# A change to a kernel

A Trainium2 kernel in raw Bass. Each change is traced through the code before it is run; then its result is given, and at the end why.

## The inputs

From the reference program:

~~~python
D_MODEL = 2048
BATCH = 1
SEQ = 256
DEPTH = 1
CHUNK = 64
D_MIX = D_MODEL
D_LRU = D_MIX // 2
D_POOL = D_MIX - D_LRU
LRU_HEADS = 16
LRU_HEAD_DIM = D_LRU // LRU_HEADS
CONV_WIDTH = 4
LRU_C = 8.0
POOL_WINDOWS = (2, 4, 8, 16)
POOL_GROUPS = len(POOL_WINDOWS)
POOL_GROUP_DIM = D_POOL // POOL_GROUPS
D_FF = ((8 * D_MODEL + 3 * 256 - 1) // (3 * 256)) * 256
N_MOD = 6
EPS = 1e-6
N_HEADS_MLA = 8
Q_LORA_RANK = 512
KV_LORA_RANK = 512
QK_NOPE_DIM = 128
QK_ROPE_DIM = 64
QK_HEAD_DIM = QK_NOPE_DIM + QK_ROPE_DIM
V_HEAD_DIM = 128
MLA_WIDTH = N_HEADS_MLA * V_HEAD_DIM
N_HEADS_SB = 8
SB_HEAD_DIM = 128
SB_WIDTH = N_HEADS_SB * SB_HEAD_DIM
D_FF_2 = -(-8 * D_MODEL // (3 * 256)) * 256
D_IN = Q_LORA_RANK + KV_LORA_RANK + QK_ROPE_DIM + 3 * SB_WIDTH + 2 * D_MODEL
Q_BLOCK = 128
ROPE_THETA = 10000.0
_drawn_inputs = setup_inputs
def setup_inputs(seed=0):
    out = dict(first_inputs(seed))
    for name, value in second_inputs(seed + 1).items():
        if name != "x":
            out[name + "_2"] = value
    return out
def setup_inputs(seed=0):
    import zlib
    import numpy as np
    out = dict(_drawn_inputs(seed))
    spreads = {}
    factors = {'g_norm_mix': 3.612,
     'b_conv': 4.468,
     'b_rg_a': 8.0,
     'b_rg_i': 8.0,
     'ls_pool': 2.705,
     'g_norm_ffn': 3.661,
     'g_norm1_2': 7.178,
     'g_norm2_2': 4.204,
     'g_q_latent_2': 8.0,
     'g_kv_latent_2': 8.0,
     'g_q_head_2': 8.0,
     'g_k_head_2': 8.0}
    for name, (base, spread) in spreads.items():
        noise = np.random.default_rng([zlib.crc32(name.encode()), seed]).standard_normal(out[name].shape)
        drawn = base * np.exp(spread * noise) if base else spread * noise
        out[name] = __import__('jax').numpy.asarray(drawn.astype(out[name].dtype))
    for name, factor in factors.items():
        out[name] = (out[name] * factor).astype(out[name].dtype)
    return out
~~~

## The kernel

This version passes the check below. Parts that the changes do not touch are left out, as marked.

~~~python
import numpy as np
from contextlib import ExitStack
import concourse.bass as bass
from concourse import mybir
F32 = mybir.dt.float32
F32R = mybir.dt.float32r
I32 = mybir.dt.int32
ALU = mybir.AluOpType
ACT = mybir.ActivationFunctionType
AX_X = mybir.AxisListType.X
T = 256
D = 2048
P = 128
KT = D // P
D_FF = 5632
LRU = 1024
HEADS = 8
EPS = 1e-6
# ... lines 19 to 25 stand in the diff
COL = {}
_at = 0
for _name, _n in PARAMS:
    COL[_name] = _at
    _at += _n
assert _at <= 512
PERM, TRI, EVEN, ODD, SB_ONE, SB_NEG, MLA_NEG, FREQ, SIGN, N_CONST = 0, 128, 256, 384, 512, 896, 1280, 1664, 1665, 1792
IDENT, ONES, INV, N_BASE = 0, 128, 256, 320
U_WIN1, U_WOUT1, U_FFN1, U_WIN2, U_KPE, U_GATES, U_LAT, U_PROJ, U_WOUT2, U_FFN2 = 0, 24, 40, 172, 204, 205, 237, 244, 260, 276
N_UNITS = 408
A_FFN1, B_FFN1, C_FFN1 = 3 + 2 + 2 * NF, 3 + 2, 2 * NF
A_WIN2, B_WIN2 = A_FFN1 + 8, B_FFN1 + 8
LAT = [("A", 8), ("B", 12), ("C", 16), ("A", 0), ("B", 4), ("C", 20), ("A", 24)]
A_LAT, B_LAT, C_LAT = A_WIN2 + 3, B_WIN2 + 2, C_FFN1 + 1 + 2
A_PROJ, B_PROJ, C_PROJ = A_LAT + 2, B_LAT + 2, C_LAT + 4
A_END, C_END = A_PROJ + 2 + 2 * NF, C_PROJ + 2 * NF
Q_WIN1, Q_WOUT1, Q_FFN1, Q_WIN2, Q_LAT, Q_PROJ_B, Q_PROJ_A, Q_WOUT2, Q_FFN2 = 0, 4, 8, 12, 16, 18, 20, 22, 26
class Count:
    def __init__(self):
        self.at, self.start, self.per, self.turn = 0, 0, 0, None
    def enter(self, turn, per):
        self.start, self.per, self.turn = self.at, per, turn
    def leave(self, turns):
        assert self.at - self.start == self.per, (self.at - self.start, self.per)
        self.at, self.per = self.start + self.per * turns, 0
# ... lines 51 to 56 left out
class Counts:
    def __init__(self):
        self.unit, self.sub = Count(), Count()
        self.A, self.B, self.C = Count(), Count(), Count()
        self.ada, self.ada_group = Count(), Count()
        self.gate, self.hid = Count(), Count()
        self.quad, self.chain = Count(), Count()
        self.all = dict(unit=self.unit, sub=self.sub, A=self.A, B=self.B, C=self.C, ada=self.ada,
                        ada_group=self.ada_group, gate=self.gate, hid=self.hid, quad=self.quad, chain=self.chain)
    def enter(self, turn, **per):
        for name, count in self.all.items():
            count.enter(turn, per.get(name, 0))
    def leave(self, turns):
# ... lines 70 to 76 stand in the diff
        def place(name, shape, dt=F32):
            n = 4
            for s in shape[1:]:
                n *= s
            t = nc.alloc_sbuf_tensor_at(name, shape, dt, offset=here[0])
            here[0] += n
            return t
        arena = here[0]
        R = place("R", [P, 88, T])
        end = here[0]
        here[0] = arena
        HID = place("HID", [P, 4, 2 * T], F32R)
        here[0] = end
        X = place("X", [P, KT, T])
        H = place("H", [P, KT, 2 * T], F32R)
        YF = place("YF", [P, KT, T])
        RAW = [place(f"RAW{i}", [P, 4, COLS]) for i in range(4)]
        WHI = [place(f"WHI{i}", [P, 2, COLS], F32R) for i in range(2)]
        WLO = [place(f"WLO{i}", [P, 2, COLS], F32R) for i in range(2)]
        PRM = place("PRM", [P, 512])
        MOD = place("MOD", [P, 192])
        BASE = place("BASE", [P, N_BASE])
        RS = place("RS", [P, T])
        CA = place("CA", [P, 32])
        MC = place("MC", [P, 16])
        SM = place("SM", [P, 32])
        rf = R[:, :, :].rearrange("p a b -> p (a b)")
        yf = YF[:, :, :].rearrange("p a b -> p (a b)")
        ident, ones = BASE[:, IDENT:IDENT + P], BASE[:, ONES:ONES + P]
        tiles = lambda a, n: rf[:, a * T:(a + n) * T]
# ... lines 107 to 112 stand in the diff
        PS = [ctx.enter_context(nc.psum_tensor(f"PS{i}", [P, 2, 512], F32)) for i in range(4)]
        PAIR = dict(A=PS[0], B=PS[1], C=PS[2])
# ... lines 115 to 121 stand in the diff
        sem = lambda n: ctx.enter_context(nc.semaphore(n))
        raw_in = [sem(f"raw_in{i}") for i in range(4)]
        hi_done, lo_done, pe_sub = sem("hi_done"), sem("lo_done"), sem("pe_sub")
        free = {p: sem(f"free_{p}") for p in "ABC"}
        ada_in = [sem(f"ada_in{i}") for i in range(4)]
# ... lines 127 to 136 stand in the diff
        conv_step, lam_done, c8_done, rg_mm, rg_sig, a_done, tanh_done, gelu_done, m2_done, root_done = (
            sem(n) for n in ("conv_step", "lam_done", "c8_done", "rg_mm", "rg_sig", "a_done", "tanh_done",
                             "gelu_done", "m2_done", "root_done"))
        pooled, pool_mm, pool_ev = sem("pooled"), sem("pool_mm"), sem("pool_ev")
        lat_sq, lat_ss, lat_ms, lat_rt, lat_ev, ang_done, trig_done = (
            sem(n) for n in ("lat_sq", "lat_ss", "lat_ms", "lat_rt", "lat_ev", "ang_done", "trig_done"))
        z_mm, z_dve, z_act, sp_done, u_mm, w_dve, a_act, y_mm, y_ev = (
            sem(n) for n in ("z_mm", "z_dve", "z_act", "sp_done", "u_mm", "w_dve", "a_act", "y_mm", "y_ev"))
        hd_sq, hd_ss, hd_ms, hd_rt, rope_in, rope_swap, hd_scaled = (
            sem(n) for n in ("hd_sq", "hd_ss", "hd_ms", "hd_rt", "rope_in", "rope_swap", "hd_scaled"))
        s_mm, s_dve, p_act, p_dve, pt_mm, pt_ev, o_mm, o_ev = (
            sem(n) for n in ("s_mm", "s_dve", "p_act", "p_dve", "pt_mm", "pt_ev", "o_mm", "o_ev"))
        s_out = sem("s_out")
# ... lines 150 to 152 left out
        def _(sp):
            c = Counts()
            def slot_free():
                if c.unit.at >= 4:
                    sp.wait_ge(lo_done, c.unit.value(-3, times=2))
                c.unit.at += 1
                return (c.unit.at - 1) % 4
            def load(w, k, col):
                slot = slot_free()
                sp.dma_start(RAW[slot][:, :, :], w[:, bass.ds(k, 4), bass.ds(col, COLS)]).then_inc(raw_in[slot], 16)
            def group(w, col, kq=4):
                for q in range(kq):
                    load(w, 4 * q, col)
            def ffn(wg, gcol, wu, ucol, wd):
                def gate_up(i):
                    group(wg, gcol + i * COLS)
                    group(wu, ucol + i * COLS)
                def down(i):
                    for n in range(4):
                        load(wd, i * 4, n * COLS)
                gate_up(0)
                gate_up(1)
                down(0)
                with sp.Fori(2, NF) as i:
                    c.enter(i - 2, unit=12)
                    gate_up(i)
# ... lines 179 to 193 stand in the diff
            group(w_in2, 0)
            group(w_in2, 512)
            OFF = 2 * 512 + 64
            with sp.Fori(0, 3) as i:
                c.enter(i, unit=8)
                group(w_in2, OFF + i * 1024)
                group(w_in2, OFF + 512 + i * 1024)
            c.leave(3)
            slot = slot_free()
            dst = RAW[slot][:, :, :].rearrange("p a (b n) -> p (a b) n", n=P)
            for half in (0, 64):
                sp.dma_start(dst[:, :, half:half + 64], w_in2[:, :, 1024:1088]).then_inc(raw_in[slot], 16)
# ... lines 206 to 232 left out
            assert c.unit.at == N_UNITS
            for tb in range(2):
                sp.wait_ge(x_in, 12 + 4 * tb)
                sp.dma_start(out[tb * P:(tb + 1) * P, :], yf[:, tb * D:(tb + 1) * D]).then_inc(s_out, 16)
            sp.wait_ge(s_out, 32)
        EXTRA = {U_KPE: 1, **{U_LAT + n: 3 for n in range(7)}}
        def landed(eng, c):
            n = c.unit.at
            extra = sum(v for u, v in EXTRA.items() if u % 4 == n % 4 and u <= n)
            eng.wait_ge(raw_in[n % 4], c.unit.value(0, times=16, over=4) + 16 * (1 + extra))
# ... lines 243 to 249 stand in the diff
                        pool.wait_ge(ada_op, c.ada.value(-3))
# ... lines 251 to 256 stand in the diff
                pool.wait_ge(pool_chain, c.chain.value())
            for g in range(4):
                ada(0, g * ADA_COLS)
            step(pool.memset(tiles(48, 8), 0.0))
            for n, w in enumerate((rg_a, rg_i)):
                dst = tiles(48 + 4 * n, 4).rearrange("p (t j) -> p t j", j=P)
                for half in range(2):
# ... lines 264 to 278 stand in the diff
                    dst, s = sums[level % 2], 1 << level
                    step(pool.tensor_copy(dst[:, :, 0:s], cur[:, :, 0:s]))
                    step(pool.tensor_tensor(dst[:, :, s:T], cur[:, :, s:T], cur[:, :, 0:T - s], ALU.add))
                    cur = dst
                inv = BASE[:, INV + 16 * g:INV + 16 * g + w]
                for a in range(2):
                    step(pool.tensor_tensor(cur[:, a, 0:w], cur[:, a, 0:w], inv, ALU.mult))
# ... lines 286 to 291 stand in the diff
                c.enter(i, ada=KT)
                ada(1, i * ADA_COLS)
            c.leave(12)
            pool.wait_ge(ada_op, c.ada.value())
            pool.dma_start(CON, att_const).then_inc(con_in, 16)
            pool.dma_start(tiles(73, 1).bitcast(I32), positions.to_broadcast([P, T])).then_inc(pos_in, 16)
        @block.scalar
        def _(act):
            c = Counts()
            def step(ins):
                c.chain.at += 1
                ins.then_inc(act_chain, 1)
                act.wait_ge(act_chain, c.chain.value())
            def hi(n=1):
                for _ in range(n):
                    j, slot = c.sub.at % 2, c.unit.at % 4
                    if j == 0:
                        landed(act, c)
                    if c.sub.at >= 2:
                        act.wait_ge(pe_sub, c.sub.value(-1))
                    nc.scalar.activation(WHI[j][:, :, :], RAW[slot][:, 2 * j:2 * j + 2, :], ACT.Copy)\
                        .then_inc(hi_done, 1)
                    c.sub.at += 1
                    c.unit.at += j
            def copy_out(pair, dst, func=ACT.Copy):
                act.wait_ge(pe_sub, c.sub.value(-2))
                nc.scalar.activation(dst, flat(pair), func).then_inc(free[pair], 1)
            def split(waits, src=YF, first=0):
                for q, (s, v) in enumerate(waits, first):
# ... lines 321 to 323 left out
            def norm(k, ready, value):
# ... lines 325 to 329 left out
                nc.scalar.activation(RS[:, :], RS[:, :], ACT.Sqrt).then_inc(rt_ready, 1)
            def win_body(tile, skip=0, before=ACT.Copy, func=ACT.Copy):
                at = lambda n: rf[:, bass.ds((tile + n) * T, 4 * T)]
                for s in range(skip, 16):
                    hi()
                    if s == 1:
                        copy_out("B", at(-4), before)
                    if s == 9:
                        copy_out("A", at(0), func)
            def ffn():
                def gate():
                    act.wait_ge(pe_sub, c.sub.value(-2))
                    if c.gate.at:
                        act.wait_ge(hid_lo, c.gate.value())
                    nc.scalar.activation(G, flat("A"), ACT.Silu).then_inc(gate_done, 1)
# ... lines 345 to 358 left out
                body()
                with act.Fori(2, NF) as i:
                    c.enter(i - 2, unit=12, sub=24, hid=1, gate=1)
                    body()
                c.leave(NF - 2)
                hi(2)
                hidden()
                hi(6)
            for block_at, r, n, c0, c1, src in rows_src:
# ... lines 368 to 376 stand in the diff
            for s in range(2, 16):
# ... lines 378 to 414 stand in the diff
            hi(2)
            norm(1, free["B"], 5)
            split([(yf_quad, 7 + q) for q in range(4)])
            ffn()
            hi(2)
            norm(2, x_done, 1)
# ... lines 421 to 425 left out
                    copy_out("A", tiles(0, 4))
# ... lines 427 to 430 left out
            for s in range(16):
                hi()
                if s == 1:
                    copy_out("B", tiles(20, 4))
# ... lines 435 to 439 left out
                    copy_out("A", tiles(24, 4))
                if s == 11:
                    act.wait_ge(lat_ms, 1)
                    nc.scalar.activation(YF[:, 8:10, :], YF[:, 8:10, :], ACT.Sqrt).then_inc(lat_rt, 1)
            hi(2)
            copy_out("B", tiles(28, 4))
            for hp in range(4):
                for s in range(16):
                    hi()
                    if s == 1 and hp == 0:
                        act.wait_ge(pe_sub, c.sub.value(-2))
                        nc.scalar.activation(KPE, PAIR["C"][:, 0, 0:T], ACT.Copy).then_inc(free["C"], 1)
                    if s == 1 and hp:
                        copy_out("B", tiles(8 * hp + 28, 4), ACT.Sigmoid)
                    if s == 4:
# ... lines 455 to 457 left out
                        nc.scalar.activation(tiles(81, 3), tiles(81, 3), ACT.Ln, bias=1.0).then_inc(z_act, 1)
                    if s == 9:
                        copy_out("A", tiles(8 * hp + 32, 4), ACT.Sigmoid)
                        act.wait_ge(w_dve, hp + 1)
                        nc.scalar.activation(tiles(81, 3), tiles(84, 3), ACT.Exp).then_inc(a_act, 1)
# ... lines 463 to 471 left out
            copy_out("B", tiles(60, 4), ACT.Sigmoid)
# ... lines 473 to 478 left out
            act.wait_ge(free["A"], A_LAT)
            act.wait_ge(free["B"], B_LAT)
            act.wait_ge(free["C"], C_LAT)
            nc.scalar.activation(tiles(77, 1), KPE, ACT.Square).then_inc(hd_sq, 1)
            for hp in range(4):
# ... lines 484 to 489 left out
                nc.scalar.activation(tiles(73, 4), tiles(73, 4), ACT.Sqrt).then_inc(hd_rt, 1)
# ... lines 491 to 500 left out
                nc.scalar.activation(SC, PAIR["B"][:, :, 0:384], ACT.Copy).then_inc(pt_ev, 1)
                act.wait_ge(o_mm, hp + 1)
                nc.scalar.activation(yf[:, 2 * hp * T:(2 * hp + 2) * T], MISC, ACT.Copy).then_inc(o_ev, 1)
# ... lines 504 to 514 left out
        def _(dve):
            c = Counts()
            def step(ins):
                c.chain.at += 1
                ins.then_inc(dve_chain, 1)
                dve.wait_ge(dve_chain, c.chain.value())
            def lo(n=1):
                for _ in range(n):
                    j, slot = c.sub.at % 2, c.unit.at % 4
                    dve.wait_ge(hi_done, c.sub.value(1))
                    nc.vector.tensor_tensor(WLO[j][:, :, :], RAW[slot][:, 2 * j:2 * j + 2, :],
                                            WHI[j][:, :, :].bitcast(F32), ALU.subtract).then_inc(lo_done, 1)
                    c.sub.at += 1
                    c.unit.at += j
            def ada(kt, layer):
                slot = c.ada.at % 4
                dve.wait_ge(ada_in[slot], c.ada.value(4, times=16, over=4))
                scalar = CA[:, 16 * layer + kt:16 * layer + kt + 1]
                if kt == 0:
                    if c.ada_group.at:
                        dve.wait_ge(ada_red, c.ada_group.value())
                    ins = nc.vector.tensor_scalar(ACC, ADA[slot], scalar, None, ALU.mult)
                else:
                    dve.wait_ge(ada_op, c.ada.value())
                    ins = nc.vector.scalar_tensor_tensor(ACC, ADA[slot], scalar, ACC, ALU.mult, ALU.add)
                ins.then_inc(ada_op, 1)
                c.ada.at += 1
            def ada_beside(layer, s, subs):
                for kt in range(KT):
                    if ADA_AFTER[subs][kt] == s:
                        ada(kt, layer)
                if s == subs - 1:
                    ada_end()
            def ada_end():
                dve.wait_ge(ada_red, c.ada_group.value(1))
                at = c.ada_group.value(0, times=8)
                nc.vector.tensor_tensor(MOD[:, bass.ds(at, 8)], SMALL[:, 0:8], PRM[:, bass.ds(at, 8)], ALU.add)\
                    .then_inc(ada_bias, 1)
                c.ada_group.at += 1
            def split(n_quads=4, src=YF, first=0):
                for q in range(first, first + n_quads):
                    c.quad.at += 1
                    dve.wait_ge(h_hi, c.quad.value())
                    nc.vector.tensor_tensor(H[:, 4 * q:4 * q + 4, T:2 * T], src[:, 4 * q:4 * q + 4, :],
                                            H[:, 4 * q:4 * q + 4, 0:T].bitcast(F32), ALU.subtract).then_inc(h_quad, 1)
            def root(k):
                dve.wait_ge(ssq_ready, k + 1)
                nc.vector.tensor_scalar(RS[:, :], MISC[:, 0:T], 1.0 / D, EPS, ALU.mult, ALU.add).then_inc(ms_ready, 1)
                dve.wait_ge(rt_ready, k + 1)
                step(nc.vector.reciprocal(RS[:, :], RS[:, :]))
            def modulated(k, gain, shift, scale, groups):
                dve.wait_ge(ada_bias, groups)
# ... lines 567 to 578 left out
            def residual(pair, g, gate):
                dve.wait_ge(pe_sub, c.sub.value(-2))
# ... lines 581 to 584 left out
                ins.then_inc(free[pair], 1)
            def win_body(layer=None, skip=0):
                for s in range(16):
                    if s >= skip:
                        lo()
                    if layer is not None:
                        ada_beside(layer, s, 16)
            def ffn(with_ada, gate):
                def product():
                    dve.wait_ge(pe_sub, c.sub.value(-2))
                    dve.wait_ge(gate_done, c.hid.value(1))
                    nc.vector.tensor_tensor(G, flat("B"), G, ALU.mult).then_inc(up_done, 1)
                def hidden():
                    dve.wait_ge(hid_hi, c.hid.value(1))
                    nc.vector.tensor_tensor(HID[:, :, T:2 * T], G.rearrange("p (a b) -> p a b", a=4),
                                            HID[:, :, 0:T].bitcast(F32), ALU.subtract).then_inc(hid_lo, 1)
                    c.hid.at += 1
                def add_down(n):
                    dve.wait_ge(pe_sub, c.sub.value(-2))
                    pair, part = "AC"[n % 2], yf[:, n * 1024:(n + 1) * 1024]
                    nc.vector.tensor_tensor(part, flat(pair), part, ALU.add).then_inc(free[pair], 1)
# ... lines 606 to 630 left out
                for s in range(2, 8):
                    lo()
                    if s in (3, 5, 7):
                        add_down((s - 3) // 2)
            def ffn_end(gate, a_free, c_free, groups):
                part = yf[:, 3 * 1024:4 * 1024]
                nc.vector.tensor_tensor(part, flat("C"), part, ALU.add).then_inc(free["C"], 1)
                dve.wait_ge(free["A"], a_free)
                dve.wait_ge(free["C"], c_free)
                dve.wait_ge(ada_bias, groups)
                for t in range(KT):
                    nc.vector.scalar_tensor_tensor(X[:, t, :], YF[:, t, :], MOD[:, gate + t:gate + t + 1],
                                                   X[:, t, :], ALU.mult, ALU.add).then_inc(x_step, 1)
            nc.vector.memset(PRAW[:, 3, :], 0.0).then_inc(praw_zero, 1)
            dve.wait_ge(prm_t, 1)
            nc.vector.tensor_copy(PRM[:, :], MISC).then_inc(prm_ready, 1)
            for n in range(8):
                dve.wait_ge(x_turned, n + 1)
                nc.vector.tensor_copy(X[:, 2 * n:2 * n + 2, :].rearrange("p a b -> p (a b)"),
                                      PS[n // 2 % 2][:, n % 2, :]).then_inc(x_in, 1)
            dve.wait_ge(cact, 1)
            dve.wait_ge(prm_ready, 1)
            dve.wait_ge(x_in, 8)
            for g in range(4):
                for kt in range(KT):
                    ada(kt, 0)
                if g == 3:
                    lo(2)
                ada_end()
# ... lines 660 to 695 stand in the diff
                ins = nc.vector.tensor_tensor_scan(R[:, 24 + t, :], R[:, t, :], R[:, 40 + t, :], 0.0, ALU.mult, ALU.add)
            step(ins)
            dve.wait_ge(gelu_done, 1)
            for q in range(2):
                nc.vector.tensor_tensor(YF[:, 4 * q:4 * q + 4, :], R[:, 24 + 4 * q:28 + 4 * q, :],
                                        R[:, 8 + 4 * q:12 + 4 * q, :], ALU.mult).then_inc(yf_quad, 1)
            split()
            dve.wait_ge(ada_bias, 6)
# ... lines 704 to 717 left out
            dve.wait_ge(pe_sub, c.sub.value(-2))
            ffn_end(mod_at(0, 5), A_FFN1, C_FFN1, 12)
            dve.wait_ge(x_step, KT)
            nc.vector.tensor_copy(SM[:, 16:17], X[:, 0, 0:1]).then_inc(x_done, 1)
# ... lines 722 to 735 left out
            for s in range(16):
                lo()
                ada_beside(1, s, 16)
                if s == 8:
                    dve.wait_ge(lat_ss, 2)
                    nc.vector.tensor_scalar(YF[:, 8:10, :], MISC.rearrange("p (a b) -> p a b", a=2), 1.0 / 512, EPS,
                                            ALU.mult, ALU.add).then_inc(lat_ms, 1)
# ... lines 743 to 758 left out
            def angle(n):
                if n == 0:
                    dve.wait_ge(con_in, 16)
                    dve.wait_ge(pos_in, 16)
# ... lines 763 to 775 left out
            for hp in range(4):
                for s in range(16):
                    lo()
                    if s == 2:
                        dve.wait_ge(z_mm, hp + 1)
                        step(nc.vector.scalar_tensor_tensor(three(78), PAIR["C"][:, :, 0:384], 128 ** -0.5,
                                                            both(SB_ONE), ALU.mult, ALU.mult))
                        nc.vector.tensor_tensor(three(78), three(78), both(SB_NEG), ALU.add).then_inc(z_dve, 1)
# ... lines 784 to 806 left out
                nc.vector.tensor_tensor(tiles(48 + 4 * g, 4), flat("C"), tiles(48 + 4 * g, 4), ALU.mult)\
                    .then_inc(free["C"], 1)
            col = lambda name: PRM[:, COL[name]:COL[name] + 1]
# ... lines 810 to 812 left out
                nc.vector.tensor_scalar(tiles(73, 4), flat("C"), 1.0 / 192, EPS, ALU.mult, ALU.add).then_inc(hd_ms, 1)
# ... lines 814 to 838 left out
                step(nc.vector.scalar_tensor_tensor(SC, PAIR["A"][:, :, 0:384], 192 ** -0.5, both(MLA_NEG), ALU.mult,
                                                    ALU.add))
# ... lines 841 to 856 left out
            def merge_a(g):
# ... lines 858 to 861 left out
                nc.vector.tensor_tensor(yf[:, 4 * g * T:4 * (g + 1) * T], ga, tiles(48 + 4 * g, 4), ALU.add)\
                    .then_inc(free[pair], 1)
# ... lines 864 to 886 left out
            for n in range(8):
                dve.wait_ge(x_turned, 8 + n + 1)
                nc.vector.tensor_copy(yf[:, n * 512:(n + 1) * 512], PS[n // 2 % 2][:, n % 2, :]).then_inc(x_in, 1)
        @block.tensor
        def _(pe):
            c = Counts()
            def mm(o, a, b, start, stop=False):
                return nc.tensor.matmul(o, a, b, start=start, stop=stop, skip_group_check=True)
            def sub(pair, src, k0, first, last, kind="W", counted=True):
                j, used, o = c.sub.at % 2, c.all[pair], PAIR[pair]
                pe.wait_ge(lo_done, c.sub.value(1))
                if first and used.at:
                    pe.wait_ge(free[pair], used.value())
# ... lines 900 to 922 left out
            def group(pair, src=H, k0=0, units=4, kind="W", quads=None, ada_after=None, counted=True, then={}):
                for s in range(2 * units):
                    if quads is not None and s % 2 == 0:
                        pe.wait_ge(h_quad, quads + s // 2 + 1)
                    sub(pair, src, k0 + 2 * s, s == 0, s == 2 * units - 1, kind, counted)
                    if s == ada_after:
                        ada_sum()
                    if s in then:
                        then[s]()
            def ada_sum():
                pe.wait_ge(ada_op, c.ada_group.value(1, times=KT))
                if c.ada_group.at:
                    pe.wait_ge(ada_bias, c.ada_group.value())
# ... lines 936 to 945 left out
            def ffn(quads, with_ada):
# ... lines 947 to 961 left out
                up(ada_after=5 if with_ada else None)
                gate()
                up()
                down(ada_24)
                with pe.Fori(2, NF) as i:
                    c.enter(i - 2, sub=24, A=2, C=2, hid=1, gate=1, ada_group=int(with_ada))
                    gate()
                    up()
                    down(ada_24)
# ... lines 971 to 976 stand in the diff
                ins = nc.tensor.transpose(MISC[:, n * P:(n + 1) * P], PRAW[:, n, :], ident)
            ins.then_inc(prm_t, 1)
            pe.wait_ge(x_rows, 32)
            for n in range(8):
                if n >= 4:
                    pe.wait_ge(x_in, n - 3)
                for k in range(2):
                    for tb in range(2):
                        at = tb * D + (2 * n + k) * P
                        ins = nc.tensor.transpose(PS[n // 2 % 2][:, n % 2, (2 * k + tb) * P:(2 * k + tb + 1) * P],
                                                  yf[:, at:at + P], ident)
                ins.then_inc(x_turned, 1)
            square_sum(0)
            for g in range(4):
# ... lines 991 to 1018 stand in the diff
            for g in range(4):
                group("AB"[g % 2], quads=Q_WOUT1 if g == 0 else None, ada_after=5 if g < 3 else None)
            square_sum(1)
            ffn(Q_FFN1, True)
            square_sum(2)
            square_sum(3)
            group("A", quads=Q_WIN2)
            group("B")
            with pe.Fori(0, 2) as i:
# ... lines 1028 to 1043 left out
            def logits(hp):
                if hp == 0:
                    pe.wait_ge(con_in, 16)
                    pe.wait_ge(free["C"], C_FFN1 + 1)
# ... lines 1048 to 1054 left out
            def tails(hp):
                pe.wait_ge(sp_done, hp + 1)
                if hp == 0:
                    pe.wait_ge(ada_bias, 24)
# ... lines 1059 to 1078 left out
            pe.wait_ge(free["A"], A_LAT)
            pe.wait_ge(free["B"], B_LAT)
            pe.wait_ge(free["C"], C_LAT)
            pe.wait_ge(y_ev, 4)
            for hp in range(4):
                pe.wait_ge(hd_sq, 1 + 3 * (hp + 1))
                pe.wait_ge(free["C"], C_LAT + hp)
# ... lines 1086 to 1090 left out
                if hp == 0:
                    pe.wait_ge(rope_in, 1)
                    mm(SMALL[:, 0:T], CON[:, PERM:PERM + P], KPE, True, True).then_inc(rope_swap, 1)
                pe.wait_ge(rope_in, hp + 2)
                mm(SMALL[:, T:2 * T], CON[:, PERM:PERM + P], R[:, 16 + hp, :], True, True).then_inc(rope_swap, 1)
# ... lines 1096 to 1114 left out
                        ins = nc.tensor.transpose(PAIR["B"][:, a, n], SC[:, a, n], ident)
# ... lines 1116 to 1135 left out
            pe.wait_ge(x_step, 2 * KT)
            for n in range(8):
                if n >= 4:
                    pe.wait_ge(x_in, 8 + n - 3)
# ... lines 1140 to 1142 left out
                ins.then_inc(x_turned, 1)
def kernel(**inputs):
# ... lines 1145 to 1148 left out
    def dram(name, a):
        a = np.ascontiguousarray(a)
        arrays[f"in_{name}"] = a
        return nc.dram_tensor(f"in_{name}", a.shape, mybir.dt.from_np(a.dtype), kind="ExternalInput").ap()
    ktiles = lambda name: dram(name, np.asarray(inputs[name]).reshape(np.shape(inputs[name])[-2:]))\
        .rearrange("(k p) n -> p k n", p=P)
    weights = [ktiles(n) for n in ("w_in", "w_out", "w_ffn_gate", "w_ffn_up", "w_ffn_down", "w_in_2", "w_uq_2",
                                   "w_ukv_2", "w_proj_mla_2", "w_proj_sb_2", "w_out_2", "w_ffn_in_2",
                                   "w_ffn_out_2")]
    ada_w = [ktiles("w_ada"), ktiles("w_ada_2")]
    rows_src = []
    for name, n in PARAMS:
        source = {"q_rope": "g_q_head_2", "k_rope": "g_k_head_2"}.get(name, name)
# ... lines 1162 to 1171 left out
        else:
            at, parts = COL[name], ((0, 64), (64, 128)) if "rope" in name else ((0, 128),)
            for c0, c1 in parts:
                first = 128 if "rope" in name else 0
                rows_src.append((at // P, at % P, 1, c0, c1, a[:, first:first + c1 - c0]))
    gates = [dram(n, np.asarray(inputs[n])[0]).rearrange("(t e) i j -> e i t j", e=2) for n in ("w_rg_a", "w_rg_i")]
    w_pool = dram("w_pool", np.asarray(inputs["w_pool"])[0]).rearrange("g (k p) n -> p (g k) n", p=P)
# ... lines 1179 to 1185 left out
    row, col = i[:, None], i[None, :]
    con = np.zeros((P, N_CONST), np.float32)
    con[:, PERM:PERM + P] = (row // 32 ^ 1 == col // 32) & (row % 32 == col % 32)
    con[:, TRI:TRI + P] = row >= col
    con[:, EVEN:EVEN + P] = row < 64
    con[:, ODD:ODD + P] = row >= 64
    one = np.ones((P, 3 * P), np.float32)
    one[:, 0:P] = one[:, 2 * P:] = row < col
    con[:, SB_ONE:SB_ONE + 3 * P] = one
    con[:, SB_NEG:SB_NEG + 3 * P] = (one - 1) * np.float32(1e30)
    for at in (0, 2 * P):
        con[:, MLA_NEG + at:MLA_NEG + at + P] = np.where(col <= row, 0, -1e30)
# ... lines 1198 to 1204 stand in the diff
~~~

## The check

Each version is built for the chip and then run in the instruction-level simulator with its race detector on. The run must end, and the outputs must be finite and agree with the reference within bounds. A version can fail by a data race, a semaphore race, a deadlock, NaN or inf, wrong values, a read of memory that it has not written, or a refusal by the build. The simulator fills memory that was never written with NaN and refuses most reads of bytes that still belong to an earlier tile. The race detector takes semaphore waits and drains, with what follows from them, as order. Queue order serves between TensorE's matmuls and transposes, except in the row-tile case below; on another engine it does not order a compute instruction's write after an earlier compute instruction's read, whatever the distance. It also counts as data races, when nothing orders them, two engines on one PSUM bank and 32-partition quadrant, reads included; two matmuls from different row tiles of one tiling mode into one bank and quadrant; and two Pool instructions in which different Q7 cores both read or both write the same 16 partitions, the cores being counted from each operand's start partition. A wait on an engine's compute instruction covers its earlier compute instructions. Most reads of SBUF or PSUM bytes last written under another tensor's name are refused, padding included.

## Change 1, to the kernel above

~~~diff
--- before.py
+++ after.py
@@ -19,7 +19,7 @@
 COLS = 512
 ADA_COLS = 1024
 NF = D_FF // COLS
-PARAMS = [("b_ada", 96), ("b_ada_2", 96), ("c", 16), ("c_2", 16), ("g_norm_mix", 16), ("g_norm_ffn", 16),
+PARAMS = [("b_ada", 96), ("b_ada_2", 96), ("g_norm_mix", 16), ("g_norm_ffn", 16),
           ("g_norm_final", 16), ("g_norm1_2", 16), ("g_norm2_2", 16), ("w_conv", 32), ("b_conv", 8),
           ("b_rg_a", 8), ("b_rg_i", 8), ("lru_lambda", 8), ("ls_pool", 8), ("g_q_latent_2", 4),
           ("g_kv_latent_2", 4), ("g_q_head_2", 1), ("g_k_head_2", 1), ("q_rope", 1), ("k_rope", 1)]
@@ -70,7 +70,7 @@
         for count in self.all.values():
             count.leave(turns)
 ADA_AFTER = {n: [k * last // 15 for k in range(KT)] for n, last in ((16, 12), (24, 19), (8, 4))}
-def build(nc, x, positions, rows_src, weights, ada_w, base_const, att_const, rg_a, rg_i, w_pool, out):
+def build(nc, x, c_rows, positions, rows_src, weights, ada_w, base_const, att_const, rg_a, rg_i, w_pool, out):
     w_in, w_out, w_gate, w_up, w_down, w_in2, w_uq, w_ukv, w_pa, w_pb, w_out2, w_ffin2, w_ffout2 = weights
     with ExitStack() as ctx:
         here = [-(-nc.sbuf_base // 64) * 64]
@@ -107,6 +107,7 @@
         ADA = [tiles(64 + 4 * i, 4) for i in range(4)]
         ACC = tiles(80, 4)
         G = tiles(84, 4)
+        CRAW = R[0:32, 2, 0:P]
         PRAW = R[:, 0:2, :].rearrange("p a (b c) -> p (a b) c", c=P)
         CON = tiles(64, 7)
         CS = [tiles(71, 1), tiles(72, 1)]
@@ -115,7 +116,7 @@
         flat = lambda pair: PAIR[pair][:, :, :].rearrange("p a b -> p (a b)")
         SMALL, MISC = PS[3][:, 0, :], PS[3][:, 1, :]
         mod_at = lambda layer, which: 96 * layer + 16 * which
-        eight = lambda first, t: PS[first + t // 4][:, t // 2 % 2, t % 2 * T:(t % 2 + 1) * T]
+        eight = lambda t: PS[t // 4][:, t // 2 % 2, t % 2 * T:(t % 2 + 1) * T]
         three = lambda t: tiles(t, 3).rearrange("p (a b) -> p a b", a=2)
         KPE = tiles(87, 1)
         SC = three(83)
@@ -127,10 +128,10 @@
         ada_op, ada_red, ada_bias = sem("ada_op"), sem("ada_red"), sem("ada_bias")
         yf_quad, h_hi, h_quad = sem("yf_quad"), sem("h_hi"), sem("h_quad")
         act_chain, dve_chain, pool_chain = sem("act_chain"), sem("dve_chain"), sem("pool_chain")
-        mix_w, base_in, con_in, pos_in, rows_in, x_rows = (
-            sem(n) for n in ("mix_w", "base_in", "con_in", "pos_in", "rows_in", "x_rows"))
-        prm_t, prm_ready, praw_zero, cact, x_turned, x_in = (
-            sem(n) for n in ("prm_t", "prm_ready", "praw_zero", "cact", "x_turned", "x_in"))
+        mix_w, base_in, c_in, con_in, pos_in, rows_in, x_rows = (
+            sem(n) for n in ("mix_w", "base_in", "c_in", "con_in", "pos_in", "rows_in", "x_rows"))
+        c_t, prm_t, prm_ready, praw_zero, cact, x_turned, x_in = (
+            sem(n) for n in ("c_t", "prm_t", "prm_ready", "praw_zero", "cact", "x_turned", "x_in"))
         sq_ready, ssq_ready, ms_ready, rt_ready = (sem(n) for n in ("sq_ready", "ssq_ready", "ms_ready", "rt_ready"))
         x_done, x_step = sem("x_done"), sem("x_step")
         gate_done, up_done, hid_hi, hid_lo = sem("gate_done"), sem("up_done"), sem("hid_hi"), sem("hid_lo")
@@ -179,15 +180,14 @@
                     down(i - 1)
                 c.leave(NF - 2)
                 down(NF - 1)
+            sp.dma_start(BASE[:, :], base_const).then_inc(base_in, 16)
+            for n, source in enumerate(c_rows):
+                sp.dma_start(CRAW[16 * n:16 * n + 16, :], source).then_inc(c_in, 16)
             sp.dma_start(yf[:, 0:D], x[0:P, :]).then_inc(x_rows, 16)
             sp.dma_start(yf[:, D:2 * D], x[P:2 * P, :]).then_inc(x_rows, 16)
-            group(w_in, 0)
-            group(w_in, COLS)
-            with sp.Fori(1, 3) as i:
-                c.enter(i - 1, unit=8)
-                group(w_in, i * 1024)
-                group(w_in, i * 1024 + COLS)
-            c.leave(2)
+            for col in (0, 2 * LRU, LRU):
+                group(w_in, col)
+                group(w_in, col + COLS)
             for g in range(4):
                 group(w_out, g * COLS)
             ffn(w_gate, 0, w_up, 0, w_down)
@@ -243,7 +243,7 @@
         @block.gpsimd
         def _(pool):
             c = Counts()
-            def ada(layer, col):
+            def ada(layer, col, beside=None):
                 for k in range(KT):
                     slot = c.ada.at % 4
                     if c.ada.at >= 4:
@@ -251,6 +251,8 @@
                     pool.dma_start(ADA[slot], ada_w[layer][:, k, bass.ds(col, ADA_COLS)])\
                         .then_inc(ada_in[slot], 16)
                     c.ada.at += 1
+                    if beside:
+                        beside(k)
             def step(ins):
                 c.chain.at += 1
                 ins.then_inc(pool_chain, 1)
@@ -264,15 +266,12 @@
                     pool.dma_start(dst[64 * half:64 * half + 64, :, 64 * half:64 * half + 64], w[half])\
                         .then_inc(mix_w, 16)
             pool.dma_start(tiles(56, 8).rearrange("p (g n) -> p g n", n=T), w_pool).then_inc(mix_w, 16)
-            with pool.Fori(0, 3) as i:
+            with pool.Fori(0, 2) as i:
                 c.enter(i, ada=KT)
                 ada(0, i * ADA_COLS + 4 * ADA_COLS)
-            c.leave(3)
-            pool.wait_ge(base_in, 16)
-            pool.wait_ge(free["A"], 3)
-            pool.wait_ge(free["B"], 3)
+            c.leave(2)
             sums = [YF[:, 12:14, :], YF[:, 14:16, :]]
-            for g in range(4):
+            def window(g):
                 src = R[:, 16 + 2 * g:18 + 2 * g, :]
                 cur, w = src, 2 << g
                 for level in range(g + 1):
@@ -286,6 +285,14 @@
                 step(pool.tensor_scalar(cur[:, :, w:T], cur[:, :, w:T], 1.0 / w, 1.0, ALU.mult, ALU.mult))
                 pool.tensor_tensor(src, cur, src, ALU.subtract).then_inc(pooled, 1)
                 pool.wait_ge(pooled, g + 1)
+            def windows(kt):
+                if kt == 3:
+                    pool.wait_ge(base_in, 16)
+                    pool.wait_ge(free["A"], 2)
+                    pool.wait_ge(free["B"], 2)
+                if kt in (3, 6, 9, 12):
+                    window(kt // 3 - 1)
+            ada(0, 6 * ADA_COLS, beside=windows)
             for b in (7, 8, 9, 10, 11):
                 ada(0, b * ADA_COLS)
             with pool.Fori(0, 12) as i:
@@ -368,9 +375,8 @@
                 if block_at == 3:
                     act.wait_ge(praw_zero, 1)
                 act.dma_start(PRAW[r:r + n, block_at, c0:c1], src).then_inc(rows_in, 16)
-            act.dma_start(BASE[:, :], base_const).then_inc(base_in, 16)
-            act.wait_ge(prm_ready, 1)
-            nc.scalar.activation(CA[:, :], PRM[:, COL["c"]:COL["c"] + 32], ACT.Silu).then_inc(cact, 1)
+            act.wait_ge(c_t, 1)
+            nc.scalar.activation(CA[:, :], MISC[:, 0:32], ACT.Silu).then_inc(cact, 1)
             hi(2)
             norm(0, x_in, 8)
             split([(yf_quad, q + 1) for q in range(4)])
@@ -378,37 +384,55 @@
                 hi()
                 if s == 9:
                     copy_out("A", tiles(0, 4))
-            with act.Fori(1, 3) as i:
-                c.enter(i - 1, unit=8, sub=16)
-                win_body(i * 8)
-            c.leave(2)
+            soft = SM[:, 8:16]
+            def sigmoids(n):
+                act.wait_ge(rg_mm, 4 * n + 4)
+                name, kind = ("b_rg_a", "b_rg_i")[n // 2], n // 2
+                for t in range(n % 2 * 4, n % 2 * 4 + 4):
+                    nc.scalar.activation(R[:, 32 + 8 * kind + t, :], flat("C")[:, t % 4 * T:(t % 4 + 1) * T],
+                                         ACT.Sigmoid, bias=PRM[:, COL[name] + t:COL[name] + t + 1]).then_inc(rg_sig, 1)
+            for s in range(16):
+                hi()
+                if s == 1:
+                    copy_out("B", tiles(4, 4))
+                if s == 3:
+                    step(nc.scalar.activation(soft, PRM[:, COL["lru_lambda"]:COL["lru_lambda"] + 8], ACT.Abs))
+                    step(nc.scalar.activation(soft, soft, ACT.Exp, scale=-1.0))
+                    nc.scalar.activation(soft, soft, ACT.Ln, bias=1.0).then_inc(lam_done, 1)
+                if s == 9:
+                    copy_out("A", tiles(16, 4))
+            for s in range(16):
+                hi()
+                if s == 0:
+                    sigmoids(0)
+                if s == 1:
+                    copy_out("B", tiles(20, 4))
+                if s in (4, 7, 10):
+                    sigmoids((s - 1) // 3)
+                if s in (5, 6):
+                    act.wait_ge(c8_done, 1)
+                    act.wait_ge(rg_sig, 8)
+                    for t in range(4 * (s - 5), 4 * (s - 5) + 4):
+                        nc.scalar.activation(R[:, t, :], R[:, 32 + t, :], ACT.Exp, scale=SM[:, t:t + 1])\
+                            .then_inc(a_done, 1)
+                if s in (8, 9):
+                    act.wait_ge(a_done, 8)
+                    for t in range(4 * (s - 8), 4 * (s - 8) + 4):
+                        nc.scalar.activation(R[:, 32 + t, :], R[:, 32 + t, :], ACT.Tanh, scale=SM[:, t:t + 1])\
+                            .then_inc(tanh_done, 1)
+                if s == 9:
+                    copy_out("A", tiles(8, 4))
+                if s == 14:
+                    act.wait_ge(m2_done, 1)
+                    nc.scalar.activation(tiles(32, 8), tiles(48, 8), ACT.Sqrt, scale=-1.0).then_inc(root_done, 1)
             hi(2)
-            copy_out("B", tiles(20, 4))
-            soft = SM[:, 8:16]
-            step(nc.scalar.activation(soft, PRM[:, COL["lru_lambda"]:COL["lru_lambda"] + 8], ACT.Abs))
-            step(nc.scalar.activation(soft, soft, ACT.Exp, scale=-1.0))
-            nc.scalar.activation(soft, soft, ACT.Ln, bias=1.0).then_inc(lam_done, 1)
-            for kind, name in enumerate(("b_rg_a", "b_rg_i")):
-                for t in range(8):
-                    act.wait_ge(rg_mm, 8 * kind + t // 2 * 2 + 2)
-                    nc.scalar.activation(R[:, 32 + 8 * kind + t, :], eight(2 * kind, t), ACT.Sigmoid,
-                                         bias=PRM[:, COL[name] + t:COL[name] + t + 1]).then_inc(rg_sig, 1)
-            act.wait_ge(c8_done, 1)
-            act.wait_ge(rg_sig, 16)
-            for t in range(8):
-                nc.scalar.activation(R[:, t, :], R[:, 32 + t, :], ACT.Exp, scale=SM[:, t:t + 1]).then_inc(a_done, 1)
-            act.wait_ge(a_done, 8)
-            for t in range(8):
-                nc.scalar.activation(R[:, 32 + t, :], R[:, 32 + t, :], ACT.Tanh, scale=SM[:, t:t + 1])\
-                    .then_inc(tanh_done, 1)
+            copy_out("B", tiles(12, 4))
             act.wait_ge(free["A"], 3)
-            act.wait_ge(free["B"], 2)
+            act.wait_ge(free["B"], 3)
             nc.scalar.activation(tiles(8, 8), tiles(8, 8), ACT.Gelu_apprx_tanh).then_inc(gelu_done, 1)
-            act.wait_ge(m2_done, 1)
-            nc.scalar.activation(tiles(32, 8), tiles(48, 8), ACT.Sqrt, scale=-1.0).then_inc(root_done, 1)
             for t in range(8):
                 act.wait_ge(pool_mm, t // 2 * 2 + 2)
-                nc.scalar.activation(YF[:, 8 + t, :], eight(0, t), ACT.Copy,
+                nc.scalar.activation(YF[:, 8 + t, :], eight(t), ACT.Copy,
                                      scale=PRM[:, COL["ls_pool"] + t:COL["ls_pool"] + t + 1]).then_inc(pool_ev, 1)
             split([(yf_quad, 5), (yf_quad, 6), (pool_ev, 4), (pool_ev, 8)])
             hi(30)
@@ -660,36 +684,45 @@
             modulated(0, COL["g_norm_mix"], mod_at(0, 0), mod_at(0, 1), 4)
             split()
             win_body(0, skip=2)
-            with dve.Fori(1, 3) as i:
-                c.enter(i - 1, unit=8, sub=16, ada=KT, ada_group=1)
-                win_body(0)
-            c.leave(2)
-            lo(2)
-            dve.wait_ge(free["A"], 3)
-            dve.wait_ge(free["B"], 3)
             tap = lambda j, t: PRM[:, COL["w_conv"] + 8 * j + t:COL["w_conv"] + 8 * j + t + 1]
-            for t in range(8):
+            def convolution(t):
+                if t == 0:
+                    dve.wait_ge(free["A"], 1)
+                    dve.wait_ge(free["B"], 1)
                 nc.vector.tensor_scalar(R[:, 24 + t, :], R[:, t, :], tap(3, t),
                                         PRM[:, COL["b_conv"] + t:COL["b_conv"] + t + 1], ALU.mult, ALU.add)\
                     .then_inc(conv_step, 1)
-            for n, j in enumerate((2, 1, 0)):
-                s = 3 - j
-                dve.wait_ge(conv_step, 8 * (n + 1))
-                for t in range(8):
+                for n, j in enumerate((2, 1, 0)):
+                    s = 3 - j
+                    dve.wait_ge(conv_step, 4 * t + n + 1)
                     nc.vector.scalar_tensor_tensor(R[:, 24 + t, s:T], R[:, t, 0:T - s], tap(j, t), R[:, 24 + t, s:T],
                                                    ALU.mult, ALU.add).then_inc(conv_step, 1)
-            dve.wait_ge(lam_done, 1)
-            step(nc.vector.scalar_tensor_tensor(SM[:, 0:8], PRM[:, COL["lru_lambda"]:COL["lru_lambda"] + 8], 0.0,
-                                                SM[:, 8:16], ALU.min, ALU.subtract))
-            nc.vector.tensor_scalar(SM[:, 0:8], SM[:, 0:8], 8.0, None, ALU.mult).then_inc(c8_done, 1)
-            dve.wait_ge(rg_sig, 16)
-            dve.wait_ge(conv_step, 32)
-            step(nc.vector.tensor_tensor(tiles(40, 8), tiles(40, 8), tiles(24, 8), ALU.mult))
-            dve.wait_ge(a_done, 8)
-            step(nc.vector.tensor_tensor(tiles(48, 8), tiles(0, 8), tiles(0, 8), ALU.mult))
-            dve.wait_ge(tanh_done, 8)
-            nc.vector.scalar_tensor_tensor(tiles(48, 8), tiles(48, 8), 1.0, tiles(32, 8), ALU.add, ALU.mult)\
-                .then_inc(m2_done, 1)
+            for s in range(16):
+                lo()
+                ada_beside(0, s, 16)
+                if 3 <= s < 11:
+                    convolution(s - 3)
+                if s == 11:
+                    dve.wait_ge(lam_done, 1)
+                    step(nc.vector.scalar_tensor_tensor(SM[:, 0:8], PRM[:, COL["lru_lambda"]:COL["lru_lambda"] + 8],
+                                                        0.0, SM[:, 8:16], ALU.min, ALU.subtract))
+                    nc.vector.tensor_scalar(SM[:, 0:8], SM[:, 0:8], 8.0, None, ALU.mult).then_inc(c8_done, 1)
+            for s in range(16):
+                lo()
+                ada_beside(0, s, 16)
+                if s == 11:
+                    dve.wait_ge(a_done, 8)
+                    dve.wait_ge(rg_mm, 16)
+                    step(nc.vector.tensor_tensor(tiles(48, 8), tiles(0, 8), tiles(0, 8), ALU.mult))
+                if s == 12:
+                    dve.wait_ge(tanh_done, 8)
+                    nc.vector.scalar_tensor_tensor(tiles(48, 8), tiles(48, 8), 1.0, tiles(32, 8), ALU.add, ALU.mult)\
+                        .then_inc(m2_done, 1)
+                if s == 13:
+                    dve.wait_ge(rg_sig, 16)
+                    dve.wait_ge(conv_step, 32)
+                    step(nc.vector.tensor_tensor(tiles(40, 8), tiles(40, 8), tiles(24, 8), ALU.mult))
+            lo(2)
             dve.wait_ge(root_done, 1)
             step(nc.vector.tensor_tensor(tiles(40, 8), tiles(40, 8), tiles(32, 8), ALU.mult))
             for t in range(8):
@@ -971,6 +1004,9 @@
                 c.leave(NF - 2)
                 down()
             pe.wait_ge(base_in, 16)
+            pe.wait_ge(c_in, 32)
+            nc.tensor.transpose(MISC[:, 0:32], CRAW, ident[0:32, 0:32]).then_inc(c_t, 1)
+            pe.wait_ge(cact, 1)
             pe.wait_ge(rows_in, 16 * len(rows_src))
             pe.wait_ge(praw_zero, 1)
             for n in range(4):
@@ -991,28 +1027,28 @@
                 ada_sum()
             group("A", quads=Q_WIN1)
             group("B", ada_after=5)
-            with pe.Fori(1, 3) as i:
-                c.enter(i - 1, sub=16, A=1, B=1, ada_group=1)
-                group("A")
-                group("B", ada_after=5)
-            c.leave(2)
+            def gates(n):
+                kind = n // 2
+                if n == 0:
+                    pe.wait_ge(conv_step, 32)
+                    pe.wait_ge(pool_chain, 1)
+                    pe.wait_ge(mix_w, 16 * 5)
+                else:
+                    pe.wait_ge(rg_sig, 4 * n)
+                for t in range(n % 2 * 4, n % 2 * 4 + 4):
+                    mm(flat("C")[:, t % 4 * T:(t % 4 + 1) * T], tiles(48 + 4 * kind, 4)[:, t * P:(t + 1) * P],
+                       R[:, 24 + t, :], True, True).then_inc(rg_mm, 1)
+            group("A")
+            group("B", ada_after=5, then={6: lambda: gates(0)})
+            group("A", then={2: lambda: gates(1), 5: lambda: gates(2)})
+            group("B", ada_after=5, then={0: lambda: gates(3)})
             pe.wait_ge(free["A"], 3)
             pe.wait_ge(free["B"], 3)
-            pe.wait_ge(conv_step, 32)
-            pe.wait_ge(pool_chain, 1)
-            pe.wait_ge(mix_w, 16 * 5)
-            for kind in range(2):
-                if kind == 1:
-                    pe.wait_ge(ada_bias, 7)
-                for t in range(8):
-                    mm(eight(2 * kind, t), tiles(48 + 4 * kind, 4)[:, t * P:(t + 1) * P], R[:, 24 + t, :], True, True)\
-                        .then_inc(rg_mm, 1)
             pe.wait_ge(pooled, 4)
-            pe.wait_ge(rg_sig, 16)
             for t in range(8):
                 g, oc = t // 2, t % 2
                 for kc in range(2):
-                    ins = mm(eight(0, t), tiles(56 + 2 * g + kc, 1)[:, oc * P:(oc + 1) * P], R[:, 16 + 2 * g + kc, :],
+                    ins = mm(eight(t), tiles(56 + 2 * g + kc, 1)[:, oc * P:(oc + 1) * P], R[:, 16 + 2 * g + kc, :],
                              kc == 0, kc == 1)
                 ins.then_inc(pool_mm, 1)
             pe.wait_ge(pool_ev, 8)
@@ -1198,7 +1234,8 @@
     con[:, FREQ] = np.float32(10000.0) ** (-(i % 32).astype(np.float32) / np.float32(32))
     con[:, SIGN] = np.where(i % 64 < 32, -1, 1)
     out = nc.dram_tensor("out_0", (T, D), F32, kind="ExternalOutput").ap()
-    build(nc, dram("x", np.asarray(inputs["x"])[0]), dram("positions", inputs["positions_2"]), rows_src, weights,
+    c_rows = [dram(n, np.asarray(inputs[n]).reshape(16, P)) for n in ("c", "c_2")]
+    build(nc, dram("x", np.asarray(inputs["x"])[0]), c_rows, dram("positions", inputs["positions_2"]), rows_src, weights,
           ada_w, dram("base_const", base), dram("att_const", con), *gates, w_pool, out)
     r = _run(nc, [arrays], core_ids=[0])
     return r.results[0]["out_0"].reshape(1, T, D)
~~~

### Trace

1. Hunks in order.
- PARAMS drops `("c", 16)` and `("c_2", 16)`, so every later `COL` moves down.
- `build` takes `c_rows`.
- `CRAW = R[0:32, 2, 0:P]` is new.
- `eight` loses `first`.
- Semaphores `c_in` and `c_t` are new.
- SP loads BASE and CRAW, and w_in columns in the order 0, 2·LRU, LRU.
- Pool: `ada` gains `beside`; the windows run inside group 6.
- ACT: `cact` comes from MISC[:, 0:32]; sigmoids, Exp, Tanh and Sqrt move into the sub loops; gates use pair C.
- DVE: convolution and recurrence preparation move into the loops.
- PE: a transpose of CRAW, and gates in pair C.
- Host: `c_rows`.

2. New column table: b_ada 0, b_ada_2 96, g_norm_mix 192, g_norm_ffn 208, g_norm_final 224, g_norm1_2 240, g_norm2_2 256, w_conv 272, b_conv 304, b_rg_a 312, b_rg_i 320, lru_lambda 328, ls_pool 336, g_q_latent_2 344, g_kv_latent_2 348, heads 352 and 353, ropes 354 and 355. The end is 356; before it was 388. `assert _at <= 512` holds.

3. Which rows of PRAW are written? A parameter at column `at` goes to block `at // P`, partition `at % P`. Before, 388 columns filled blocks 0, 1 and 2 entirely, and block 3 rows 0..3. The zero fill `nc.vector.memset(PRAW[:, 3, :], 0.0)` covered the rest of block 3. Now columns 256..355 fill block 2 rows 0..99 only, and block 3 gets no parameters. Rows 100..127 of `PRAW[:, 2, :]` have no parameter behind them, and the memset is not in the diff, so it still names block 3.

4. Does anything else write those bytes first? PRAW is R[:, 0:2, :]; block 2 is tile 1, bytes 0..511. HID shares the arena, but is first written in the FFN. CRAW lies in tile 2. The first `copy_out("A", tiles(0, 4))` comes after norm 0, hence after the parameter transposes. The part of the host code that builds rows for the longer parameters is left out; the printed branch appends one row per single parameter, and the table has no entry for rows 356..383. Nothing printed fills them.

5. Who reads them? PE runs `for n in range(4)` with `nc.tensor.transpose(MISC[:, n * P:(n + 1) * P], PRAW[:, n, :], ident)`: all 128 partitions of each block. At n = 2 it reads partitions 100..127, which nobody wrote. The waits `rows_in` and `praw_zero` are met by the loads and by a memset of another block, so they do not help. The simulator holds NaN there. The Trainium skill's TensorE page describes a transpose as `out = in.T @ identity`, a sum over partitions; as arithmetic, NaN times 0 would spread over columns 256..383 of MISC, which stand for PRM's conv weights, biases and lambda. If values are only moved, NaN still reaches MISC columns 356..383, which `tensor_copy(PRM[:, :], MISC)` reads. Either way the read is certain on every schedule.

6. The c path: SP fills CRAW in two DMAs on `c_in`, 32 in all; PE waits `base_in` 16 and `c_in` 32, transposes [32, 128] into MISC[:, 0:32], and ACT waits `c_t` 1 before Silu. PE then waits `cact` before writing MISC again, so PE and ACT do not meet on that bank. `c` occupies columns 0..15 and `c_2` 16..31, as CA's `16 * layer + kt` expects.

7. w_in order: columns 0 to A/B tiles 0..7, then 2048 to tiles 16..23, then 1024 to tiles 8..15. ACT's copies go to 0, 4, 16, 20, 8, 12. They agree. The units still total 24.

8. Can the gates deadlock? PE stops after the seventh sub of the second B group (loop sub 14) for `conv_step` 32. DVE finishes convolution(7) at s = 10, after lo(10), whose hi depends on earlier pe_sub. `convolution(0)` at s = 3 wants free A 1 and B 1; ACT gives them at s = 9 of the first block and s = 1 of the second. Step 4t + n + 1 counts: t = 0 gives 1, 2, 3; t = 7 gives 29, 30, 31; the end is 32. No cycle arises there.

9. Third block: sigmoids(0) at s = 0 wants `rg_mm` 4, already issued after sub 14. gates(1) after sub 2 wants `rg_sig` 4; ACT's sigmoids(1) at s = 4 wants 8. gates(2) after sub 5 wants 8, sigmoids(2) at s = 7 wants 12. gates(3) after sub 8 wants 12, sigmoids(3) at s = 10 wants 16. Each requirement lies earlier. Pair C is rewritten only after the preceding four sigmoids have read it.

10. The old PE wait `rg_sig` 16 is gone. Pool matmuls write PS[0] and PS[1], not C; later `pool_ev` 8 comes after all ACT sigmoids, and a wait on an engine's compute instruction covers its earlier compute instructions, so the FFN's first use of C is ordered. DVE overwrites gate weights 48..55 only after `rg_mm` 16.

11. Exp overwrites tiles 0..7 at s = 5 and 6 after `c8_done`, a DVE increment later than all convolution reads. Tanh waits `a_done` 8. DVE's s = 12 uses `tanh_done` 8 from ACT's s = 9; ACT's Sqrt at s = 14 waits `m2_done`, from DVE s = 12. This closes without a cycle.

12. Pool windows: at kt = 3 of group 6, Pool waits free A 2 and B 2, met by ACT at s = 9 of the second block and s = 1 of the third. DVE's kt = 4 falls at s = 3, after those. YF 12..15 are written after the split that read them, and `pooled` 4 gates PE.

13. Weighing: the new pipeline holds in the printed lines. The shortened table does not: block 2 of PRAW loses 28 rows, and the zero fill stays on block 3. The read happens at the parameter transpose, near the start, before any of the moved work. The forecast is a read of never-written SBUF; if it is reported only through its contents, it would appear as NaN.

Verdict before the run: it reads memory that it has not written, or goes out of bounds (chance of passing: 5 in 100).

### Result

The version produced NaN or inf.

~~~text
NonfiniteError: PS3 has 3584 nan elements, 5.46875%
~~~

## Trying a fix

Steps 3 to 5 of the trace found this. Rows 100..127 of `PRAW[:, 2, :]` become columns 356..383: 28 columns times 128 partitions are the 3584 nan elements in PS3. A repair must zero blocks 2 and 3 before parameter rows land in them.

~~~diff
--- before.py
+++ after.py
@@ -373,5 +373,5 @@
                 hi(6)
             for block_at, r, n, c0, c1, src in rows_src:
-                if block_at == 3:
+                if block_at >= 2:
                     act.wait_ge(praw_zero, 1)
                 act.dma_start(PRAW[r:r + n, block_at, c0:c1], src).then_inc(rows_in, 16)
@@ -666,5 +666,5 @@
                     nc.vector.scalar_tensor_tensor(X[:, t, :], YF[:, t, :], MOD[:, gate + t:gate + t + 1],
                                                    X[:, t, :], ALU.mult, ALU.add).then_inc(x_step, 1)
-            nc.vector.memset(PRAW[:, 3, :], 0.0).then_inc(praw_zero, 1)
+            nc.vector.memset(PRAW[:, 2:4, :], 0.0).then_inc(praw_zero, 1)
             dve.wait_ge(prm_t, 1)
             nc.vector.tensor_copy(PRM[:, :], MISC).then_inc(prm_ready, 1)
~~~

One memset now fills every row of blocks 2 and 3, and each load into block 2 is issued after it, so the transposes read only written bytes. `praw_zero` still counts to 1, and the memset waits on nothing, so no deadlock comes with it. CRAW lies in tile 2, outside PRAW. The main risk is a fault in the moved gates, convolution or windows, which the early stop hid; their printed waits appear to close. Chance of passing: 88 in 100.

The patched version passed the check.

The run confirms that filling both blocks ahead of the loads cures the read; the patched version was not run on a chip. "A repair must zero blocks 2 and 3" is too strong: block 3 was zeroed already. The patch gives up the freedom of the block 2 loads, which now wait for `praw_zero`, and keeps an all-zero block 3 in the transposes. Neither hunk was tested alone.

## Why change 1 failed

The deciding rule is the check's: memory that was never written holds NaN. Before the change, parameters filled block 2 to its last row, and the memset covered what they left of block 3, the partly filled last one.

On a chip (not run) leftovers would reach columns 356..383, which no `COL` entry names. Whether a leftover NaN could spread further is not settled: the Trainium skill's TensorE page gives a transpose as `in.T @ identity`, while the message's count shows values only moved.

The trace in hindsight. The cause was right, and the message took the NaN form that step 13 allowed for. Steps 3 and 5 decided it. Step 5 left two readings open, and the count settles them for the simulator: a sum would have made 128 × 128 = 16384 NaN elements, so values were moved. Step 4 noted that the host branch for longer parameters is left out, but the table has no entries for those rows. The patched version keeps the rest of the pipeline of steps 6 to 12, so those closures stand in the simulator. The trace named no second fault, and the run showed none.

To carry over. When a packed parameter table is shortened, recompute which rows the parameters no longer fill, both in the partly filled block and in any block left empty after it. Check that a zero fill covers every such row that a transpose still reads, or that the transpose leaves it out, and that loads into rows which the fill also writes are ordered after the fill.
